# A change to a kernel

A Trainium2 kernel in raw Bass. Each change is traced through the code before it is run; then its result is given, and at the end why.

## The inputs

From the reference program:

~~~python
D_MODEL = 1024
BATCH = 1
SEQ = 1024
DEPTH = 1
N_META = 16
EPS = 1e-6
MLA_HEADS = 8
Q_LORA_RANK = 384
KV_LORA_RANK = 256
QK_NOPE_DIM = 128
QK_ROPE_DIM = 64
V_HEAD_DIM = 128
MLA_WIDTH = MLA_HEADS * V_HEAD_DIM
ROPE_THETA = 10000.0
Q_BLOCK = 128
HGRN_KEY_DIM = 128
HGRN_HEADS = D_MODEL // HGRN_KEY_DIM
HGRN_VAL_DIM = D_MODEL // HGRN_HEADS
HGRN_K_WIDTH = HGRN_HEADS * HGRN_KEY_DIM
HGRN_V_WIDTH = HGRN_HEADS * HGRN_VAL_DIM
CHUNK = 64
SUB_CHUNK = 16
N_SUB = CHUNK // SUB_CHUNK
HGRN_PAD = CHUNK - N_META
D_FF = -(-8 * D_MODEL // (3 * 256)) * 256
IN_SIZES = [Q_LORA_RANK, KV_LORA_RANK, QK_ROPE_DIM,
            HGRN_K_WIDTH, HGRN_K_WIDTH, HGRN_K_WIDTH, HGRN_V_WIDTH, HGRN_V_WIDTH,
            D_MODEL, D_MODEL]
IN_WIDTH = int(sum(IN_SIZES))
IN_SPLIT = [int(v) for v in np.cumsum(IN_SIZES)[:-1]]
kernel_name = "hybrid_mla_hgrn2_gated_encoder"
_drawn_inputs = setup_inputs
def setup_inputs(seed: int = 0) -> dict:
    key = jax.random.key(seed)
    ks = jax.random.split(key, 20)
    f32 = jnp.float32
    nrm = lambda k, shape, fan_in: jax.random.normal(k, shape, f32) * fan_in ** -0.5
    gain = lambda k, shape: 1.0 + 0.02 * jax.random.normal(k, shape, f32)
    return {
        "x": jax.random.normal(ks[0], (BATCH, SEQ, D_MODEL), f32),
        "meta_tokens": jax.random.normal(ks[1], (N_META, D_MODEL), f32),
        "g_mix_pre": gain(ks[2], (DEPTH, D_MODEL)),
        "w_in": nrm(ks[3], (DEPTH, D_MODEL, IN_WIDTH), D_MODEL),
        "g_cq": gain(ks[4], (DEPTH, Q_LORA_RANK)),
        "g_ckv": gain(ks[5], (DEPTH, KV_LORA_RANK)),
        "w_uq": nrm(ks[6], (DEPTH, Q_LORA_RANK, MLA_HEADS * (QK_NOPE_DIM + QK_ROPE_DIM)), Q_LORA_RANK),
        "w_ukv": nrm(ks[7], (DEPTH, KV_LORA_RANK, MLA_HEADS * (QK_NOPE_DIM + V_HEAD_DIM)), KV_LORA_RANK),
        "lb_logits": 0.1 * jax.random.normal(ks[8], (DEPTH + 1, 2, HGRN_K_WIDTH), f32),
        "g_hgrn": gain(ks[9], (DEPTH, HGRN_VAL_DIM)),
        "w_o": nrm(ks[10], (DEPTH, D_MODEL, D_MODEL), D_MODEL),
        "g_mix_post": gain(ks[11], (DEPTH, D_MODEL)),
        "g_ffn_pre": gain(ks[12], (DEPTH, D_MODEL)),
        "w_gate": nrm(ks[13], (DEPTH, D_MODEL, D_FF), D_MODEL),
        "w_up": nrm(ks[14], (DEPTH, D_MODEL, D_FF), D_MODEL),
        "w_down": nrm(ks[15], (DEPTH, D_FF, D_MODEL), D_FF),
        "g_ffn_post": gain(ks[16], (DEPTH, D_MODEL)),
    }
def setup_inputs(seed=0):
    import zlib
    import numpy as np
    out = dict(_drawn_inputs(seed))
    spreads = {}
    factors = {'meta_tokens': 2.798,
     'g_cq': 8.0,
     'g_ckv': 8.0,
     'lb_logits': 22.475,
     'g_hgrn': 25.128,
     'g_mix_post': 3.428,
     'g_ffn_pre': 3.474,
     'g_ffn_post': 17.473}
    for name, (base, spread) in spreads.items():
        noise = np.random.default_rng([zlib.crc32(name.encode()), seed]).standard_normal(out[name].shape)
        drawn = base * np.exp(spread * noise) if base else spread * noise
        out[name] = __import__('jax').numpy.asarray(drawn.astype(out[name].dtype))
    for name, factor in factors.items():
        out[name] = (out[name] * factor).astype(out[name].dtype)
    return out
~~~

## The kernel

This version passes the check below. Parts that the changes do not touch are left out, as marked.

~~~python
from contextlib import ExitStack
import numpy as np
import concourse.bass as bass
from concourse import mybir
F32 = mybir.dt.float32
F32R = mybir.dt.float32r
U32 = mybir.dt.uint32
ACT = mybir.ActivationFunctionType
ALU = mybir.AluOpType
AX = mybir.AxisListType
P = 128
D = 1024
SEQ = 1024
META = 16
L = SEQ + META
ROW = 64
LP = -(-L // ROW) * ROW
RAW = -(-6 * L // ROW) * ROW
EPS = 1e-6
KT = D // P
HEADS = 8
Q_RANK, KV_RANK, ROPE = 384, 256, 64
QT, KVT = Q_RANK // P, KV_RANK // P
# ... lines 24 to 30 left out
HALF = 512
# ... lines 32 to 36 left out
class At:
    def __init__(self, base, j=None, step=1):
        self.base, self.j, self.step = base, j, step
    def count(self, per, k, lag=0):
        n = (self.base - lag) * per + k
        return n if self.j is None else self.j * (per * self.step) + n
    def index(self):
        return self.base if self.j is None else self.j * self.step + self.base
class Signal:
    def __init__(self, sem, per):
        self.sem, self.per = sem, per
    def wait(self, eng, at, k, lag=0):
        n = at.count(self.per, k, lag)
        if at.j is None and n <= 0:
            return
        assert at.j is not None or n > 0
        eng.wait_ge(self.sem, n)
def three(pe, out, wh, wl, xh, xl, start, stop):
    pe.matmul(out, wh, xh, start=start, stop=False)
    pe.matmul(out, wh, xl, start=False, stop=False)
    return pe.matmul(out, wl, xh, start=False, stop=stop)
class Weights:
    def __init__(self, nc, t, sb):
        self.raw = sb("w_raw", [P, 2 * KT * P], F32)
# ... lines 61 to 63 left out
        self.hi, self.lo = (sb(f"w_{n}", [P, 2 * KT * P], F32R) for n in ("hi", "lo"))
        self.sem_in = [Signal(t.sem(f"w_in{i}"), 3 * 16) for i in range(2)]
        self.hi_done, self.lo_done = Signal(t.sem("w_hi_done"), 6), Signal(t.sem("w_lo_done"), 6)
# ... lines 67 to 78 left out
        def sb(name, shape, dt=F32):
            return c.enter_context(nc.sbuf_tensor(name, shape, dt))
# ... lines 81 to 94 left out
        bank = [c.enter_context(nc.psum_tensor(f"n_bank{i}", [P, HALF], F32)) for i in range(BANKS)]
        sum_bank = c.enter_context(nc.psum_tensor("n_sums", [P, HALF], F32))
        sem = t.sem
# ... lines 98 to 362 left out
        self.after = [sum(len(x) for x in chunks[:s + 1]) for s in range(6)]
# ... lines 364 to 395 left out
        def sb(name, shape, dt=F32):
            return c.enter_context(nc.sbuf_tensor(name, shape, dt))
        w_raw, w_hi, w_lo, w_in, w_hi_done, w_lo_done = weights.of_blocks()
        raw = {n: t.raw[:, s * L:s * L + (L if n == "ff" else SEQ)] for s, n in enumerate(IN_HGRN)}
# ... lines 400 to 415 left out
        bank = [c.enter_context(nc.psum_tensor(f"h_bank{i}", [P, HALF], F32)) for i in range(8)]
        ends_bank, in_bank, o_bank, u_bank = bank[4:8]
        def signal(name, per):
            return Signal(t.sem(name), per)
# ... lines 420 to 446 left out
        def place(dd, name, g=0):
# ... lines 448 to 802 left out
                def project(p, h, s):
                    made = projections(p)
                    w_lo_done.wait(pe, p, s + 1)
                    for i, (a, w) in enumerate(made.chunks[s]):
                        e = made.first(s) + i
                        same = [x for x in range(e) if made.banks[x] == made.banks[e]]
                        if same:
                            proj_copied.wait(pe, p, same[-1] + 1)
                        else:
                            last_use = max(x for x in range(N_PROJ) if OF_HEAD.banks[x] == made.banks[e])
                            proj_copied.wait(pe, p, last_use + 1, lag=1)
                        out = bank[made.banks[e]][:, 0:w]
                        for k in range(KT):
                            last = three(pe, out, w_hi[s % 2][:, k, :], w_lo[s % 2][:, k, :], hn_hi[:, k, a:a + w],
                                         hn_lo[:, k, a:a + w], k == 0, k == KT - 1)
                            if k == KT - 1:
                                last.then_inc(proj_done.sem, 1)
                            if h is not None:
                                for at, name, j in PE_STEPS:
                                    if at == e * KT + k:
                                        steps[name](h, j)
# ... lines 824 to 833 left out
def dram_block(x, i):
    return x[bass.ds(i, 1)].rearrange("a p k m -> (a p) k m")
LK = (TT + 1) * P
TAIL = HALF // 2
HEAD = L - TAIL
KEYS = [(0, 384), (384, HEAD - 384), (HEAD, TAIL)]
def key_at(a, w):
    a += LP - L if a >= HEAD else 0
    return slice(a, a + w)
STAGES = 3
class Latents:
    def __init__(self, t, weights, memory, semaphores):
        def sb(name, shape, dt=F32):
            return memory.enter_context(t.nc.sbuf_tensor(name, shape, dt))
        def signal(name, per):
            return Signal(semaphores.enter_context(t.nc.semaphore(name)), per)
        self.mixed_first = sb("mixed_first", [P, KT, HALF])
        with ExitStack() as place:
            self.mixed_parts = {x: place.enter_context(t.nc.sbuf_tensor(f"mixed_first_{x}", [P, KT, HALF], F32R))
# ... lines 853 to 859 stand in the diff
                        signal("aw_in", 16), signal("aw_hi_done", 1), signal("aw_lo_done", 1))
def latents(nc, t, lat):
    with ExitStack() as c:
        def sb(name, shape, dt=F32):
            return c.enter_context(nc.sbuf_tensor(name, shape, dt))
        stage = [sb(f"mv_stage{i}", [P, HALF]) for i in range(STAGES)]
        w_raw = [sb(f"lw_raw{i}", [P, KVT, HALF]) for i in range(2)]
        w_hi = [sb(f"lw_hi{i}", [P, KVT, HALF], F32R) for i in range(2)]
        w_lo = [sb(f"lw_lo{i}", [P, KVT, HALF], F32R) for i in range(2)]
        aw_raw, aw_hi, aw_lo, aw_in, aw_hi_done, aw_lo_done = lat.weights
        TILES = [("ckv", 0), ("ckv", 1), ("cq", 0), ("cq", 1), ("cq", 2)]
        width = {"ckv": L, "cq": SEQ, "kr": L}
        chunks = {"ckv": CHUNKS3, "cq": CHUNKS2}
        raw = {x: t.raw[:, s * L:s * L + width[x[0]]] for s, x in enumerate(LATENTS)}
        square = {x: sb(f"l_square_{x[0]}{x[1]}", [P, width[x[0]]]) for x in TILES}
        rs = {n: sb(f"rs_{n}", [P, width[n]]) for n in ("ckv", "cq")}
        hi, lo = ({n: lat.parts[n, x] for n in ("ckv", "cq")} for x in ("hi", "lo"))
        turned = sb("kr_turned", [P, L])
        bank = [c.enter_context(nc.psum_tensor(f"l_bank{i}", [P, HALF], F32)) for i in range(8)]
        sum_banks = {"cq": bank[3:5], "ckv": bank[5:8]}
        sem = t.sem
        w_in, table_in = [sem(f"lw_in{i}") for i in range(2)], sem("table_in")
        w_hi_done, w_lo_done = sem("lw_hi_done"), sem("lw_lo_done")
# ... lines 883 to 885 left out
        scaled, hi_done, lo_done = ([{n: sem(f"{e}_{n}") for n in width} for e in ("scaled", "hi_done", "lo_done")])
# ... lines 887 to 891 left out
        with nc.Block() as block:
# ... lines 893 to 897 left out
                sp.dma_start(aw_raw[:], t.d["w_head"][0]).then_inc(aw_in.sem, 16)
# ... lines 899 to 915 left out
            def _(act):
# ... lines 917 to 946 left out
                for u in range(len(units)):
                    value_copy(u)
                    if u % 2 and u // 2 < QT:
                        latent_hi("cq", u // 2)
                    if u == 2:
                        weight_hi(1)
# ... lines 953 to 959 stand in the diff
            @block.vector
            def _(dve):
                for x in BY_DVE:
                    dve.tensor_tensor(square[x][:], raw[x], raw[x], ALU.mult).then_inc(squared[x], 1)
                dve.wait_ge(table_in, 16)
                dve.tensor_tensor(turned[:], raw["kr", 0], lat.table[:], ALU.mult).then_inc(turned_done, 1)
                for n, tiles in (("ckv", KVT), ("cq", QT)):
# ... lines 967 to 969 left out
                    for i in range(tiles):
                        dve.wait_ge(hi_done[n], i + 1)
                        dve.wait_ge(scaled[n], i + 1)
                        dve.scalar_tensor_tensor(out=lo[n][:, i, 0:width[n]], in0=raw[n, i], scalar=t.gain(n, i),
                                                 in1=hi[n][:, i, 0:width[n]].bitcast(F32), op0=ALU.mult,
# ... lines 975 to 983 stand in the diff
                    for i in range(tiles):
# ... lines 985 to 1006 left out
def attention_heads(nc, t, weights, lat, used):
    with ExitStack() as c:
        def sb(name, shape, dt=F32):
            return c.enter_context(nc.sbuf_tensor(name, shape, dt))
        rec = [sb(f"rec{i}", [P, HALF]) for i in range(2)]
        mixed_second = sb("mixed_second", [P, HALF])
# ... lines 1013 to 1023 stand in the diff
        LAST = L - P
# ... lines 1025 to 1030 stand in the diff
        turned_lo = [sb(f"prob_lo{i}", [P, HALF], F32R) for i in range(RING)]
# ... lines 1032 to 1057 stand in the diff
                                                                            "p_done"))
        turn_done, p_hi, p_lo, pv_done = (signal(n, 2 * TILES) for n in ("turn_done", "p_hi", "p_lo", "pv_done"))
        gated, mix_done = signal("gated", 2), signal("mix_done", 2)
# ... lines 1061 to 1074 left out
        with nc.Block() as block:
            @block.sync
# ... lines 1077 to 1088 stand in the diff
                        sp.dma_start(v_raw[:, 0:TT, :], t.d_mv[:, 0:TT, bass.ts(hp, P)]).then_inc(v_in.sem, 16)
                        sp.dma_start(v_raw[META_AT:P, TT, :],
                                     t.d_mv[0:META, TT, bass.ts(hp, P)]).then_inc(v_in.sem, 16)
                    if h is not None:
                        hh = h.index()
                        for i in range(2):
                            mix_done.wait(sp, h, i + 1, lag=1)
                            cols = slice(i * HALF, (i + 1) * HALF)
                            sp.dma_start(gate[i][:], dram_head(t.d_ga, hh)[:, cols]).then_inc(gate_in[i].sem, 16)
                            sp.dma_start(rec[i][:], dram_head(t.d_r, hh)[:, cols]).then_inc(gate_in[i].sem, 16)
# ... lines 1099 to 1105 stand in the diff
                iterations(sp, both)
            @block.gpsimd
            def _(pool):
                pool.memset(minus_scale[:], -SM_SCALE).then_inc(cleared, 1)
# ... lines 1110 to 1122 stand in the diff
                    pool.tensor_tensor(v["lo", par][:], v_raw, v["hi", par][:].bitcast(F32), ALU.subtract
# ... lines 1124 to 1129 stand in the diff
                            else:
                                weights(p, 2)
                        if cur is not None and (p is not None or cur[1] == 0):
# ... lines 1133 to 1135 left out
                            pool.tensor_tensor(mixed(x, i), mixed(x, i), rec[i][:].unsqueeze(1), ALU.add
                                               ).then_inc(mix_done.sem, 1)
                iterations(pool, both)
            @block.scalar
            def _(act):
# ... lines 1141 to 1147 stand in the diff
                        par = p.base % 2
                        piece_done.wait(act, p, i + 1)
# ... lines 1150 to 1162 stand in the diff
                    pv_done.wait(act, p, 0, lag=1)
                    act.copy(v["hi", par][:], v_raw).then_inc(v_hi_done.sem, 1)
# ... lines 1165 to 1181 left out
                def split_high(k):
                    if k == 0:
                        piece_done.wait(act, At(HEADS - 1), NP_)
                    mix_done.wait(act, At(k), 1)
                    act.copy(lat.mixed_parts["hi"][:, k, :], lat.mixed_first[:, k, :]).then_inc(first_hi, 1)
                def segment(cur, nxt, p, which):
# ... lines 1188 to 1200 stand in the diff
                            if 2 * j + 3 < TILES:
# ... lines 1202 to 1204 left out
                        if j == 1 and p is not None:
                            if which == 0:
# ... lines 1207 to 1223 stand in the diff
                        return
                    for which, (cur, nxt) in enumerate(segments(p, h)):
                        segment(cur, nxt, p, which)
                iterations(act, both)
            @block.vector
# ... lines 1229 to 1256 stand in the diff
                    head_done.wait(dve, x, e + 1)
# ... lines 1258 to 1288 left out
                def split_low(k):
                    dve.wait_ge(first_hi, k + 1)
                    dve.tensor_tensor(lat.mixed_parts["lo"][:, k, :], lat.mixed_first[:, k, :],
                                      lat.mixed_parts["hi"][:, k, :].bitcast(F32), ALU.subtract).then_inc(first_lo, 1)
                def segment(cur, nxt, p, which):
                    last = p is None
# ... lines 1295 to 1305 stand in the diff
                        if cur is not None:
                            low(cur, 2 * j + 2)
                        if nxt is not None:
                            find_shift(nxt, j)
                        if cur is not None and 2 * j + 3 < TILES:
                            low(cur, 2 * j + 3)
                        if nxt is not None and j:
# ... lines 1313 to 1318 stand in the diff
                        h, i = cur
                        pv_done.wait(dve, h, (i + 1) * TILES)
                        gate_in[i].wait(dve, h, 32)
                        if i:
# ... lines 1323 to 1340 stand in the diff
                        begin(p)
# ... lines 1342 to 1346 left out
            def _(pe):
                def project(p, i):
                    _, first_w, n, of, a, w, out = PIECES[i]
                    if i == 0:
# ... lines 1351 to 1378 stand in the diff
                    qs = slice(j * P, (j + 1) * P)
                    for n, (q, k) in enumerate((("hi", "hi"), ("hi", "lo"), ("lo", "hi"))):
# ... lines 1381 to 1410 stand in the diff
                def turn(cur, k):
                    h, i = cur
                    p_lo.wait(pe, h, i * TILES + k - 1)
# ... lines 1414 to 1420 left out
                def multiply(cur, k, p=None):
                    h, i = cur
                    par = h.base % 2
# ... lines 1424 to 1431 stand in the diff
                          k == TILES - 1).then_inc(pv_done.sem, 1)
                def segment(cur, nxt, p, which):
# ... lines 1434 to 1444 stand in the diff
                        if cur is not None:
# ... lines 1446 to 1452 stand in the diff
                            multiply(cur, 2 * j + 1)
# ... lines 1454 to 1475 stand in the diff
                        return
                    for which, (cur, nxt) in enumerate(segments(p, h)):
# ... lines 1478 to 1480 left out
def output_and_ffn(nc, t, weights, mixed_first, mixed_out, last_mixed, last_rec):
    with ExitStack() as c:
        def sb(name, shape, dt=F32):
            return c.enter_context(nc.sbuf_tensor(name, shape, dt))
# ... lines 1485 to 1487 left out
        MP_ = KT // 2
        DIRECT = 4
# ... lines 1490 to 1494 left out
        w_raw, w_hi, w_lo = weights.blocks()
# ... lines 1496 to 1499 left out
        in_first = {x: sb(f"ffn_in0_{x}", [P, KT, HALF], F32R) for x in ("hi", "lo")}
# ... lines 1501 to 1507 left out
        in_second = {x: sb(f"ffn_in1_{x}", [P, KT, HALF], F32R) for x in ("hi", "lo")}
# ... lines 1509 to 1512 left out
        t_parts = {x: sb(f"t_{x}", [P, 4, MP_, HALF], F32R) for x in ("hi", "lo")}
        bank = [c.enter_context(nc.psum_tensor(f"f_bank{i}", [P, HALF], F32)) for i in range(8)]
# ... lines 1515 to 1558 left out
        sem = t.sem
        w_in = [sem(f"fw_in{i}") for i in range(2)]
        w_hi_done, w_lo_done, w_used = sem("fw_hi_done"), sem("fw_lo_done"), sem("fw_used")
        OUT_BLOCKS = 2 * KT
        TILES = 2 * DIRECT
# ... lines 1564 to 2019 left out
                    dve.tensor_tensor(in_second["lo"][:, k, :], mixed_raw[:, k, :], in_second["hi"][:, k, :].bitcast(F32),
                                      ALU.subtract).then_inc(m_lo, 1)
# ... lines 2022 to 2037 left out
                    dve.tensor_tensor(ffn_in[s]["lo"][:, m, :], n[s][:, m, :], ffn_in[s]["hi"][:, m, :].bitcast(F32),
                                      ALU.subtract).then_inc(n_lo, 1)
# ... lines 2040 to 2063 left out
                    dve.tensor_tensor(t_parts["lo"][:, i], t_raw[i], t_parts["hi"][:, i].bitcast(F32), ALU.subtract
                                      ).then_inc(t_lo_done, 1)
# ... lines 2066 to 2086 left out
                    dve.tensor_tensor(hidden("lo", s, f), hidden_raw(s, f), hidden("hi", s, f).bitcast(F32), ALU.subtract
                                      ).then_inc(hid_lo, 1)
# ... lines 2089 to 2286 left out
                def project(b, between=(None, None)):
                    s = b // KT
                    if b:
                        pe.wait_ge(w_lo_done, b)
                    if b >= 2:
                        pe.wait_ge(o_squared, b - 1)
                    for k in range(KT):
                        if b == KT:
                            pe.wait_ge(m_lo, k + 1)
                        last = three(pe, bank[b % 2][:], w_hi[b % 2][:, k, :], w_lo[b % 2][:, k, :],
                                     mixed[s]["hi"][:, k, :], mixed[s]["lo"][:, k, :], k == 0, k == KT - 1)
                        if k == between[0]:
                            between[1]()
                    last.then_inc(o_done, 1)
# ... lines 2301 to 2407 left out
    def sem(self, name):
        handle = self.sems.enter_context(self.nc.semaphore(name))
        self.taken.append(handle)
        return handle
# ... lines 2412 to 2414 left out
    def const(self, name):
        i = [n for n, _ in CONSTS].index(name)
        return self.consts[:, i * P:(i + 1) * P]
# ... lines 2418 to 2428 left out
    parts = [np.ones((P, P)), s == q, s % 64 == q % 64, s <= q, s > q]
    return np.ascontiguousarray(np.concatenate([np.asarray(x, np.float32) for x in parts], axis=1))
# ... lines 2431 to 2434 left out
    cos, sin = np.cos(ang), np.sin(ang)
    return np.ascontiguousarray(np.concatenate([cos, cos, -sin, sin], axis=0).astype(np.float32))
def bass_hybrid_encoder_layer(nc, d, out):
    with ExitStack() as ctx:
# ... lines 2439 to 2443 left out
        t.d_mixed = nc.dram_tensor("mixed", (HEADS, P, HALF), F32, kind="Internal").ap()
# ... lines 2445 to 2454 left out
        ctx.enter_context(nc.sbuf_tensor("to_row", [P, 40], F32))
        weights = Weights(nc, t, lambda name, shape, dt: ctx.enter_context(nc.sbuf_tensor(name, shape, dt)))
        with nc.sbuf_tensor("raw", [P, RAW], F32) as raw:
            t.raw = raw
            with nc.sbuf_tensor("hn_hi", [P, KT, LP], F32R) as hi, nc.sbuf_tensor("hn_lo", [P, KT, LP], F32R) as lo, \
# ... lines 2460 to 2472 left out
def moving_last(w, n, m):
    return np.asarray(w).reshape(n, P, m).transpose(1, 0, 2)
def lay_out(x, meta_tokens, g_mix_pre, w_in, g_cq, g_ckv, w_uq, w_ukv, lb_logits, g_hgrn, w_o, g_mix_post,
# ... lines 2476 to 2480 left out
    at = np.cumsum([0, Q_RANK, KV_RANK, ROPE] + [D] * 7)
# ... lines 2482 to 2485 left out
    swap = np.concatenate([np.arange(ROPE), np.arange(ROPE // 2, ROPE), np.arange(ROPE // 2)])
    kr = moving_last(w[:, col["kr"] + swap], KT, P)
# ... lines 2488 to 2497 stand in the diff
    a["w_v"] = w_v.reshape(P, KVT, 2, HALF).transpose(2, 0, 1, 3)
    tiles = lambda m, n, k: np.stack([moving_last(np.asarray(m)[:, i * P:(i + 1) * P], k, P) for i in range(n)])
# ... lines 2500 to 2506 left out
    a["gains"] = np.concatenate([
        columns(g_mix_pre[0], KT), columns(g_cq[0], QT), columns(g_ckv[0], KVT), columns(g_hgrn[0], 1),
# ... lines 2509 to 2514 stand in the diff
    from concourse.bass_utils import run_bass_kernel_spmd
# ... lines 2516 to 2523 left out
~~~

## The check

Each version is built for the chip and then run in the instruction-level simulator with its race detector on. The run must end, and the outputs must be finite and agree with the reference within bounds. A version can fail by a data race, a semaphore race, a deadlock, NaN or inf, wrong values, a read of memory that it has not written, or a refusal by the build. The simulator fills memory that was never written with NaN and refuses most reads of bytes that still belong to an earlier tile.

## Change 1, to the kernel above

~~~diff
--- before.py
+++ after.py
@@ -853,7 +853,9 @@
                                 for x in ("hi", "lo")}
         self.parts = {(n, x): sb(f"{n}_{x}", [P, k, w], F32R)
                       for n, k, w in (("cq", QT, SEQ), ("ckv", KVT, LK)) for x in ("hi", "lo")}
-        self.kr = sb("kr_pair", [P, LP], F32R)
+        self.kr = {"hi": sb("kr_hi", [P, LP], F32R)}
+        with ExitStack() as place:
+            self.kr["lo"] = place.enter_context(t.nc.sbuf_tensor("kr_lo", [P, LP], F32R))
         self.table = sb("rope_table", [P, LP])[:, 0:L]
         self.values_out = [semaphores.enter_context(t.nc.semaphore(f"mv_out{i}")) for i in range(STAGES)]
         self.weights = (*(x[0] for x in weights.blocks()),
@@ -953,7 +955,7 @@
                     if u == 6:
                         for x, (a, w) in enumerate(KEYS):
                             act.wait_ge(folded, x + 1)
-                            act.copy(lat.kr[:, key_at(a, w)], bank[x][:, 0:w]).then_inc(hi_done["kr"], 1)
+                            act.copy(lat.kr["hi"][:, key_at(a, w)], bank[x][:, 0:w]).then_inc(hi_done["kr"], 1)
                     if u == 8:
                         act.wait_ge(aw_in.sem, 16)
                         act.copy(aw_hi[:], aw_raw[:]).then_inc(aw_hi_done.sem, 1)
@@ -975,9 +977,9 @@
                                                  op1=ALU.subtract).then_inc(lo_done[n], 1)
                 for x, (a, w) in enumerate(KEYS):
                     dve.wait_ge(hi_done["kr"], x + 1)
-                    low = slice(P - ROPE, P)
-                    dve.tensor_tensor(lat.kr[low, key_at(a, w)], bank[x][low, 0:w],
-                                      lat.kr[low, key_at(a, w)].bitcast(F32), ALU.subtract).then_inc(lo_done["kr"], 1)
+                    dve.tensor_tensor(lat.kr["lo"][:, key_at(a, w)], bank[x][:, 0:w],
+                                      lat.kr["hi"][:, key_at(a, w)].bitcast(F32), ALU.subtract
+                                      ).then_inc(lo_done["kr"], 1)
             @block.tensor
             def _(pe):
                 for n, tiles in (("ckv", KVT), ("cq", QT)):
@@ -1013,11 +1015,10 @@
         both_parts = ("hi", "lo")
         cq, ckv = ({x: lat.parts[n, x] for x in both_parts} for n in ("cq", "ckv"))
         kr = lat.kr
-        table = lat.table
         w_raw, w_hi, w_lo, w_in, w_hi_done, w_lo_done = lat.weights
         q_nope = {(x, i): sb(f"q_nope_{x}{i}", [P, HALF], F32R) for x in both_parts for i in range(2)}
         gate, *rope_parts = weights.halves_of_second()
-        q_rope = {(x, i): rope_parts[n][i] for n, x in enumerate(both_parts) for i in range(2)}
+        q_rope = {(b, i): rope_parts[b][i] for b in range(2) for i in range(2)}
         q_turned = sb("q_turned", [P, HALF])
         k_nope = {(x, i): sb(f"k_nope_{x}{i}", [P, LP], F32R) for x in both_parts for i in range(2)}
         TILES, QS = TT + 1, HALF // P
@@ -1025,6 +1026,7 @@
         META_AT = P - META
         v_raw = t.raw[:, QS * L:QS * L + TILES * P].rearrange("p (k m) -> p k m", k=TILES)
         v = {(x, i): sb(f"v_{x}{i}", [P, TILES, P], F32R) for x in both_parts for i in range(2)}
+        q_swapped = t.raw[:, QS * L + TILES * P:QS * L + TILES * P + HALF]
         prob = [t.raw[:, 0:QS * L].rearrange("p (j k) -> p j k", j=QS), sb("prob1", [P, QS, L])]
         RING = 3
         turned_hi = [sb(f"prob_hi{i}", [P, HALF], F32R) for i in range(RING)]
@@ -1032,26 +1034,39 @@
         top, top_tail, shift = ([sb(f"{n}{i}", [P, QS]) for i in range(2)] for n in ("top", "top_tail", "shift"))
         sums, sums_tail, inv = ([sb(f"{n}{i}", [P, QS]) for i in range(2)] for n in ("sums", "sums_tail", "inv"))
         minus_scale = sb("minus_scale", [P, 1])
+        q_raw = sb("q_raw", [P, HALF])
+        turn_table = [sb(f"turn_table{i}", [P, SEQ]) for i in range(2)]
         def mixed(h, i):
             return mixed_second[:].unsqueeze(1) if i else lat.mixed_first[:, bass.ds(h.index(), 1), :]
         s_bank = [c.enter_context(nc.psum_tensor(f"a_scores{i}", [P, 2 * HALF], F32)) for i in range(2)]
         bank = [c.enter_context(nc.psum_tensor(f"a_bank{i}", [P, HALF], F32)) for i in range(4)]
         tail_bank, turn_bank, o_bank = bank[0], bank[1:3], bank[3]
         first, second = s_bank[0][:, 0:HALF], s_bank[0][:, HALF:2 * HALF]
-        PIECES = [("k", 2 * QT, KVT, ckv, a, w, out) for (a, w), out in zip(KEYS, (first, second, tail_bank[:]))]
-        for i in range(2):
-            PIECES.append((f"nope{i}", 0, QT, cq, i * HALF, HALF, first))
-            PIECES.append((f"rope{i}", QT, QT, cq, i * HALF, HALF, second))
+        K, NOPE, ROPES = (first_w for first_w in (QT, 0, QT + KVT))
+        keys_of = [("k", K, KVT, ckv, a, w, out) for (a, w), out in zip(KEYS, (first, first, tail_bank[:]))]
+        nope_of = [("nope", NOPE, QT, cq, i * HALF, HALF, second) for i in range(2)]
+        PIECES = [keys_of[0], nope_of[0], keys_of[1], keys_of[2], nope_of[1]]
         NP_ = len(PIECES)
-        OF_SEGMENT = (range(5), range(5, 7))
-        BY_ACT = [i for i, piece in enumerate(PIECES) if not piece[0].startswith("rope")]
+        OF_SEGMENT = (range(4), range(4, 5))
+        SWAPS = [slice(i * ROPE // 2, (i + 1) * ROPE // 2) for i in range(4)]
+        ROWS = [slice(b * ROPE, (b + 1) * ROPE) for b in range(2)]
+        def even(p):
+            return p is not None and p.base % 2 == 0
+        def pair(p):
+            return At(p.base // 2, p.j, 1)
+        def after(p):
+            return At(p.base + 1, p.j, p.step)
+        def width_of(p):
+            return KT if even(p) else QT + KVT
         def signal(name, per):
             return Signal(t.sem(name), per)
         cleared = t.sem("attention_cleared")
         v_in, v_hi_done, v_lo_done = signal("av_in", 32), signal("av_hi_done", 1), signal("av_lo_done", 1)
-        piece_done, piece_hi, piece_read = (signal("a_piece", NP_), signal("a_piece_hi", len(BY_ACT)),
-                                            signal("a_read", NP_))
-        fold_done, fold_hi, fold_lo = signal("fold_done", 2), signal("fold_hi", 2), signal("fold_lo", 2)
+        piece_done, piece_hi, piece_read = (signal(n, NP_) for n in ("a_piece", "a_piece_hi", "a_read"))
+        rope_done, rope_raw, rope_cos, rope_swapped = (signal("rope_done", 2), signal("rope_raw", 2),
+                                                       signal("rope_cos", 2), signal("rope_swapped", 8))
+        rope_added, rope_hi, rope_lo = signal("rope_added", 2), signal("rope_hi", 4), signal("rope_lo", 4)
+        turns_in = t.sem("turns_in")
         head_done, s_done = signal("s_head_done", 2 * QS), signal("s_done", 2 * QS)
         top_done, shift_done = signal("top_done", 4 * QS), signal("shift_done", 2 * QS)
         exp_done, sum_done, inv_done, p_done = (signal(n, 2 * QS) for n in ("exp_done", "sum_done", "inv_done",
@@ -1077,12 +1092,14 @@
             def _(sp):
                 for s in used:
                     sp.sem_clear(s)
+                for i in range(2):
+                    sp.dma_start(turn_table[i][:], t.d["turns"][i]).then_inc(turns_in, 16)
                 def both(p, h):
                     if p is not None:
                         v_hi_done.wait(sp, p, 1, lag=1)
                         v_lo_done.wait(sp, p, 1, lag=1)
                         if p.j is None and p.base == 0:
-                            sp.wait_ge(cleared, 4)
+                            sp.wait_ge(cleared, 2)
                             for n, out in enumerate(lat.values_out):
                                 sp.wait_ge(out, 16 * len(range(n, 2 * (TT + 1), STAGES)))
                         hp = p.index()
@@ -1099,7 +1116,9 @@
                     if p is not None:
                         w_hi_done.wait(sp, p, 1)
                         w_lo_done.wait(sp, p, 1)
-                        sp.dma_start(w_raw[:], dram_block(t.d["w_head"], p.index() + 1)).then_inc(w_in.sem, 16)
+                        n = width_of(after(p))
+                        sp.dma_start(w_raw[:, 0:n, :], dram_block(t.d["w_head"], p.index() + 1)[:, 0:n, :]
+                                     ).then_inc(w_in.sem, 16)
                     if p is not None and h is not None:
                         mix_done.wait(sp, h, 2)
                         sp.dma_start(dram_head(t.d_mixed, hh), mixed_second[:]).then_inc(mixed_out.sem, 16)
@@ -1110,13 +1129,20 @@
                 pool.wait_ge(cleared, 1)
                 pool.memset(v_raw[:, TT, :], 0.0).then_inc(cleared, 1)
                 pool.wait_ge(cleared, 2)
-                for half in range(2):
-                    pool.memset(q_rope["lo", half][ROPE:P, :].bitcast(F32), 0.0).then_inc(cleared, 1)
-                pool.wait_ge(cleared, 4)
+                pool.wait_ge(turns_in, 32)
                 def weights(at, k):
                     w_hi_done.wait(pool, at, k)
-                    pool.tensor_tensor(w_lo[:], w_raw[:], w_hi[:].bitcast(F32), ALU.subtract
+                    n = width_of(after(at))
+                    pool.tensor_tensor(w_lo[:, 0:n, :], w_raw[:, 0:n, :], w_hi[:, 0:n, :].bitcast(F32), ALU.subtract
                                        ).then_inc(w_lo_done.sem, 1)
+                def swap(p, half):
+                    rope_raw.wait(pool, pair(p), half + 1)
+                    rope_added.wait(pool, pair(p), half)
+                    for to, rows in enumerate(SWAPS):
+                        src = SWAPS[to ^ 1]
+                        pool.tensor_tensor(q_swapped[rows, :], q_raw[src, :],
+                                           turn_table[1][src, half * HALF:(half + 1) * HALF], ALU.mult
+                                           ).then_inc(rope_swapped.sem, 1)
                 def values(p):
                     par = p.base % 2
                     v_hi_done.wait(pool, p, 1)
@@ -1124,6 +1150,8 @@
                                        ).then_inc(v_lo_done.sem, 1)
                 def both(p, h):
                     for which, (cur, nxt) in enumerate(segments(p, h)):
+                        if even(p):
+                            swap(p, which)
                         if p is not None:
                             if which == 0:
                                 values(p)
@@ -1141,7 +1169,9 @@
                 def weights(at, k):
                     w_in.wait(act, at, 16 * k)
                     piece_done.wait(act, at, NP_ * (k - 1))
-                    act.copy(w_hi[:], w_raw[:]).then_inc(w_hi_done.sem, 1)
+                    rope_done.wait(act, pair(at), 2)
+                    n = width_of(after(at))
+                    act.copy(w_hi[:, 0:n, :], w_raw[:, 0:n, :]).then_inc(w_hi_done.sem, 1)
                 def piece(p, i):
                     name, _, _, _, a, w, src = PIECES[i]
                     if name == "k":
@@ -1150,13 +1180,19 @@
                         s_done.wait(act, p, 0, lag=1)
                         act.copy(k_nope["hi", par][:, key_at(a, w)], src[:, 0:w]).then_inc(piece_hi.sem, 1)
                         return
-                    half = int(name[-1])
+                    half = a // HALF
                     s_done.wait(act, p, (half + 1) * QS, lag=1)
                     piece_done.wait(act, p, i + 1)
                     act.copy(q_nope["hi", half][:], src).then_inc(piece_hi.sem, 1)
-                def fold_high(p, half):
-                    fold_done.wait(act, p, half + 1)
-                    act.copy(q_rope["hi", half][:], o_bank[:]).then_inc(fold_hi.sem, 1)
+                def raw_rope(p, half):
+                    rope_done.wait(act, pair(p), half + 1)
+                    rope_swapped.wait(act, pair(p), 4 * half)
+                    act.copy(q_raw[:], o_bank[:]).then_inc(rope_raw.sem, 1)
+                def rope_high(p, half):
+                    rope_added.wait(act, pair(p), half + 1)
+                    for b in range(2):
+                        s_done.wait(act, p, (half + 1) * QS, lag=2 - b)
+                        act.copy(q_rope[b, half][ROWS[b], :], q_turned[ROWS[b], :]).then_inc(rope_hi.sem, 1)
                 def values(p):
                     par = p.base % 2
                     v_in.wait(act, p, 32)
@@ -1188,13 +1224,12 @@
                     last = p is None
                     if p is not None:
                         for i in OF_SEGMENT[which]:
-                            if i in BY_ACT:
-                                piece(p, i)
+                            piece(p, i)
+                    if even(p):
+                        raw_rope(p, which)
                     if cur is not None:
                         high(cur, 0)
                         high(cur, 1)
-                    if p is not None:
-                        fold_high(p, which)
                     for j in range(QS):
                         if cur is not None:
                             high(cur, 2 * j + 2)
@@ -1207,17 +1242,22 @@
                                 values(p)
                             else:
                                 weights(p, 2)
+                        if j == 2 and even(p):
+                            rope_high(p, which)
                         if last:
                             split_high(which * QS + j)
                 def begin(p):
-                    for i in BY_ACT:
+                    raw_rope(p, 0)
+                    for i in range(NP_):
                         piece(p, i)
+                    rope_high(p, 0)
+                    raw_rope(p, 1)
                     values(p)
-                    for half in range(2):
-                        fold_high(p, half)
                     weights(p, 2)
                     for j in range(QS):
                         softmax((p, 0), j)
+                        if j == 2:
+                            rope_high(p, 1)
                 def both(p, h):
                     if h is None:
                         begin(p)
@@ -1229,28 +1269,31 @@
             def _(dve):
                 def piece(p, i):
                     name, _, _, _, a, w, src = PIECES[i]
-                    if i in BY_ACT:
-                        piece_hi.wait(dve, p, BY_ACT.index(i) + 1)
+                    piece_hi.wait(dve, p, i + 1)
                     if name == "k":
                         par = p.base % 2
                         dve.tensor_tensor(k_nope["lo", par][:, key_at(a, w)], src[:, 0:w],
                                           k_nope["hi", par][:, key_at(a, w)].bitcast(F32),
                                           ALU.subtract).then_inc(piece_read.sem, 1)
                         return
-                    half = int(name[-1])
-                    if name.startswith("nope"):
-                        dve.tensor_tensor(q_nope["lo", half][:], src, q_nope["hi", half][:].bitcast(F32),
-                                          ALU.subtract).then_inc(piece_read.sem, 1)
-                    else:
-                        piece_done.wait(dve, p, i + 1)
-                        fold_done.wait(dve, p, half)
-                        dve.tensor_tensor(q_turned[:], src, table[:, a:a + w],
-                                          ALU.mult).then_inc(piece_read.sem, 1)
-                def fold_low(p, half):
-                    fold_hi.wait(dve, p, half + 1)
-                    dve.tensor_tensor(q_rope["lo", half][0:ROPE, :], o_bank[0:ROPE, :],
-                                      q_rope["hi", half][0:ROPE, :].bitcast(F32), ALU.subtract
-                                      ).then_inc(fold_lo.sem, 1)
+                    half = a // HALF
+                    dve.tensor_tensor(q_nope["lo", half][:], src, q_nope["hi", half][:].bitcast(F32),
+                                      ALU.subtract).then_inc(piece_read.sem, 1)
+                def rope_by_cos(p, half):
+                    rope_done.wait(dve, pair(p), half + 1)
+                    rope_lo.wait(dve, pair(p), 2 * half)
+                    dve.tensor_tensor(q_turned[:], o_bank[:], turn_table[0][:, half * HALF:(half + 1) * HALF],
+                                      ALU.mult).then_inc(rope_cos.sem, 1)
+                def rope_add(p, half):
+                    rope_swapped.wait(dve, pair(p), 4 * (half + 1))
+                    rope_cos.wait(dve, pair(p), half + 1)
+                    dve.tensor_tensor(q_turned[:], q_turned[:], q_swapped, ALU.add).then_inc(rope_added.sem, 1)
+                def rope_low(p, half):
+                    for b in range(2):
+                        rope_hi.wait(dve, pair(p), 2 * half + b + 1)
+                        dve.tensor_tensor(q_rope[b, half][ROWS[1 - b], :], q_turned[ROWS[b], :],
+                                          q_rope[b, half][ROWS[b], :].bitcast(F32), ALU.subtract
+                                          ).then_inc(rope_lo.sem, 1)
                 def find_top(nxt, j):
                     x, i = nxt
                     e = i * QS + j
@@ -1295,11 +1338,11 @@
                     if p is not None:
                         for i in OF_SEGMENT[which]:
                             piece(p, i)
+                    if even(p):
+                        rope_by_cos(p, which)
                     if cur is not None:
                         low(cur, 0)
                         low(cur, 1)
-                    if p is not None:
-                        fold_low(p, which)
                     for j in range(QS):
                         if nxt is not None:
                             find_top(nxt, j)
@@ -1313,6 +1356,10 @@
                             normalize(nxt, j - 1)
                         if nxt is not None and j == QS - 1:
                             normalize(nxt, j)
+                        if even(p) and j == 1:
+                            rope_add(p, which)
+                        if even(p) and j == QS - 1:
+                            rope_low(p, which)
                         if last:
                             split_low(which * QS + j)
                     if cur is not None:
@@ -1323,18 +1370,24 @@
                             mixed_out.wait(dve, h, 16, lag=1)
                         dve.tensor_tensor(mixed(h, i), o_bank[:].unsqueeze(1), gate[i][:].unsqueeze(1), ALU.mult
                                           ).then_inc(gated.sem, 1)
-                dve.wait_ge(cleared, 4)
+                dve.wait_ge(cleared, 2)
+                dve.wait_ge(turns_in, 32)
                 def begin(p):
+                    rope_by_cos(p, 0)
                     for i in range(NP_ - 1):
                         piece(p, i)
-                    fold_low(p, 0)
+                    rope_add(p, 0)
                     piece(p, NP_ - 1)
-                    fold_low(p, 1)
+                    rope_low(p, 0)
+                    rope_by_cos(p, 1)
                     for j in range(QS):
                         find_top((p, 0), j)
                         find_shift((p, 0), j)
                         if j:
                             normalize((p, 0), j - 1)
+                        if j == 1:
+                            rope_add(p, 1)
+                    rope_low(p, 1)
                     normalize((p, 0), QS - 1)
                 def both(p, h):
                     if h is None:
@@ -1351,28 +1404,28 @@
                         w_lo_done.wait(pe, p, 1)
                         exp_done.wait(pe, p, QS - 1, lag=1)
                     elif i == 2:
+                        piece_read.wait(pe, p, 1)
+                    elif i == 3:
                         exp_done.wait(pe, p, QS, lag=1)
-                    elif i == 3:
-                        piece_read.wait(pe, p, 1)
                     elif i == 4:
+                        exp_done.wait(pe, p, 2 * QS - 1, lag=1)
                         piece_read.wait(pe, p, 2)
-                    elif i == 5:
-                        exp_done.wait(pe, p, 2 * QS - 1, lag=1)
-                        piece_read.wait(pe, p, 4)
-                    elif i == 6:
-                        piece_read.wait(pe, p, 5)
                     for k in range(n):
                         last = three(pe, out[:, 0:w], w_hi[:, first_w + k, :], w_lo[:, first_w + k, :],
                                      of["hi"][:, k, a:a + w], of["lo"][:, k, a:a + w], k == 0, k == n - 1)
                     last.then_inc(piece_done.sem, 1)
-                def fold(p, half, cur):
-                    piece_read.wait(pe, p, 5 + 2 * half)
-                    fold_lo.wait(pe, p, half)
+                def project_rope(p, half, cur):
+                    w_lo_done.wait(pe, p, 1)
                     if cur is not None:
                         h, i = cur
                         gated.wait(pe, h, i)
-                    pe.matmul(o_bank[:], t.const("fold"), q_turned[:], start=True, stop=True
-                              ).then_inc(fold_done.sem, 1)
+                    rope_raw.wait(pe, pair(p), half)
+                    rope_cos.wait(pe, pair(p), half)
+                    cols = slice(half * HALF, (half + 1) * HALF)
+                    for k in range(QT):
+                        last = three(pe, o_bank[:], w_hi[:, ROPES + k, :], w_lo[:, ROPES + k, :], cq["hi"][:, k, cols],
+                                     cq["lo"][:, k, cols], k == 0, k == QT - 1)
+                    last.then_inc(rope_done.sem, 1)
                 def nope_terms(nxt, j, out, a, w):
                     x, i = nxt
                     par = x.base % 2
@@ -1381,30 +1434,34 @@
                         pe.matmul(out, q_nope[q, i][:, qs], k_nope[k, par][:, key_at(a, w)], start=(n == 0), stop=False)
                 def rope_terms(nxt, j, out, a, w):
                     x, i = nxt
-                    qs = slice(j * P, (j + 1) * P)
-                    pe.matmul(out, q_rope["hi", i][:, qs], kr[:, key_at(a, w)], start=False, stop=False)
-                    return pe.matmul(out, q_rope["lo", i][:, qs], kr[:, key_at(a, w)], start=False, stop=True)
+                    q = q_rope[x.base % 2, i][:, j * P:(j + 1) * P]
+                    pe.matmul(out, q, kr["hi"][:, key_at(a, w)], start=False, stop=False)
+                    return pe.matmul(out, q, kr["lo"][:, key_at(a, w)], start=False, stop=True)
                 def parts_of(j):
                     return ((s_bank[j % 2][:, 0:HALF], 0, HALF), (s_bank[j % 2][:, HALF:HEAD], HALF, HEAD - HALF))
                 def score_head(nxt, j, p):
                     x, i = nxt
                     exp_done.wait(pe, x, i * QS + j - 1)
                     if j == 0:
-                        if p is not None:
-                            piece_read.wait(pe, p, 7 if i == 0 else 5)
+                        if p is None:
+                            piece_read.wait(pe, x, NP_)
                         else:
-                            piece_read.wait(pe, x, 4 + 2 * i)
+                            piece_read.wait(pe, p, 3 if i else 4)
                     parts = parts_of(j)
-                    for part in parts:
-                        nope_terms(nxt, j, *part)
+                    nope_terms(nxt, j, *parts[0])
+                    if j == 0 and i == 0:
+                        piece_read.wait(pe, x, NP_)
+                    nope_terms(nxt, j, *parts[1])
                     if j == 0:
-                        fold_lo.wait(pe, x, i + 1)
+                        rope_lo.wait(pe, pair(x), 2 * i + 2)
                     for part in parts:
                         last = rope_terms(nxt, j, *part)
                     last.then_inc(head_done.sem, 1)
-                def score_tail(nxt, j):
+                def score_tail(nxt, j, p):
                     x, i = nxt
                     exp_done.wait(pe, x, i * QS + j)
+                    if j == 0 and p is not None:
+                        piece_read.wait(pe, p, 4)
                     part = (tail_bank[:, j % 2 * TAIL:(j % 2 + 1) * TAIL], HEAD, TAIL)
                     nope_terms(nxt, j, *part)
                     rope_terms(nxt, j, *part).then_inc(s_done.sem, 1)
@@ -1424,8 +1481,9 @@
                     if k == 0:
                         v_lo_done.wait(pe, h, 1)
                         gated.wait(pe, h, i)
-                        if p is not None:
-                            fold_lo.wait(pe, p, i + 1)
+                        if even(p):
+                            rope_raw.wait(pe, pair(p), i + 1)
+                            rope_cos.wait(pe, pair(p), i + 1)
                     p_lo.wait(pe, h, i * TILES + k + 1)
                     three(pe, o_bank[:], v["hi", par][:, k, :], v["lo", par][:, k, :],
                           turned_hi[k % RING][:], turned_lo[k % RING][:], k == 0,
@@ -1434,11 +1492,11 @@
                     if p is not None:
                         for i in OF_SEGMENT[which]:
                             project(p, i)
+                    if even(p):
+                        project_rope(p, which, cur)
                     if cur is not None:
                         turn(cur, 0)
                         turn(cur, 1)
-                    if p is not None:
-                        fold(p, which, cur)
                     for j in range(QS):
                         if nxt is not None:
                             score_head(nxt, j, p)
@@ -1446,7 +1504,7 @@
                             turn(cur, 2 * j + 2)
                             multiply(cur, 2 * j, p)
                         if nxt is not None:
-                            score_tail(nxt, j)
+                            score_tail(nxt, j, p)
                         if cur is not None:
                             if 2 * j + 3 < TILES:
                                 turn(cur, 2 * j + 3)
@@ -1454,22 +1512,13 @@
                     if cur is not None:
                         multiply(cur, TILES - 1)
                 def begin(p):
-                    for i in range(NP_ - 1):
+                    project_rope(p, 0, None)
+                    for i in range(NP_):
                         project(p, i)
-                    fold(p, 0, None)
-                    project(p, NP_ - 1)
-                    first_part, second_part = parts_of(0)
-                    piece_read.wait(pe, p, NP_ - 1)
-                    nope_terms((p, 0), 0, *first_part)
-                    fold(p, 1, None)
-                    nope_terms((p, 0), 0, *second_part)
-                    for part in (first_part, second_part):
-                        last = rope_terms((p, 0), 0, *part)
-                    last.then_inc(head_done.sem, 1)
-                    score_tail((p, 0), 0)
-                    for j in range(1, QS):
+                    project_rope(p, 1, None)
+                    for j in range(QS):
                         score_head((p, 0), j, p)
-                        score_tail((p, 0), j)
+                        score_tail((p, 0), j, p)
                 def both(p, h):
                     if h is None:
                         begin(p)
@@ -2488,10 +2537,12 @@
     a["w_hgrn"] = np.stack([block(n, h) for h in range(HEADS) for n in IN_HGRN]
                            + [kr if n == "kr" else block(n, i) for n, i in LATENTS])
     uq, ukv = np.asarray(w_uq[0]), np.asarray(w_ukv[0])
+    pair = np.arange(ROPE)
+    rope_of = lambda h: np.concatenate([h * (P + ROPE) + P + pair, (h + 1) * (P + ROPE) + P + pair])
     a["w_head"] = np.stack([np.concatenate([
         moving_last(uq[:, h * (P + ROPE):h * (P + ROPE) + P], QT, P),
-        moving_last(uq[:, h * (P + ROPE) + P + swap], QT, P),
-        moving_last(ukv[:, h * 2 * P:h * 2 * P + P], KVT, P)], axis=1) for h in range(HEADS)]
+        moving_last(ukv[:, h * 2 * P:h * 2 * P + P], KVT, P),
+        moving_last(uq[:, rope_of(h - h % 2)], QT, P)], axis=1) for h in range(HEADS)]
         + [moving_last(np.asarray(w_o[0])[:, 0:P], KT, P)])
     w_v = np.concatenate([moving_last(ukv[:, h * 2 * P + P:h * 2 * P + 2 * P], KVT, P)
                                for h in range(HEADS)], axis=2)
@@ -2509,6 +2560,8 @@
         columns(g_mix_post[0], KT), columns(g_ffn_pre[0], KT), columns(g_ffn_post[0], KT),
         np.full((P, 1), EPS, np.float32)], axis=1)
     a["consts"], a["rope"] = constants(), rope_table()
+    cos, sin = a["rope"][0:ROPE // 2, 0:SEQ], a["rope"][P - ROPE // 2:, 0:SEQ]
+    a["turns"] = np.stack([np.concatenate([cos] * 4), np.concatenate([sin, -sin] * 2)])
     return {k: np.ascontiguousarray(v) for k, v in a.items()}
 def kernel(**inputs):
     import concourse.bacc as bacc
~~~

### Trace

1. Hunks, in order.
- `Latents`: `kr` becomes `kr["hi"]` and `kr["lo"]`, each [P, LP] F32R; `kr["lo"]` is allocated inside an `ExitStack` that closes at once.
- `latents`: ACT copies into `kr["hi"]`; DVE writes `kr["lo"]` on all partitions.
- `attention_heads` set-up: `q_rope[b, i]` keyed by head parity; new `q_swapped` (in `t.raw`), `q_raw`, `turn_table`; 5 `PIECES`; `rope_*` signals counted per `pair(p)`; `turns_in`.
- SP: two table loads, `cleared` 4 to 2, weight load of width `width_of`.
- POOL: memsets of `q_rope` removed, `swap` added.
- ACT: `raw_rope`, `rope_high` replace `fold_high`; `weights` waits on `rope_done`.
- DVE: `rope_by_cos`, `rope_add`, `rope_low` replace `fold_low`.
- PE: `project_rope` into `o_bank`, new piece waits, `rope_terms` on `kr["hi"]`, `kr["lo"]`.
- Host: `w_head` reordered to nope, keys, rope pair; `turns` added.

2. Is `kr["lo"]` overlapped once its place is freed? The next allocation is `self.table = sb("rope_table", [P, LP])`, same size: LP = 1088, 4352 bytes. If the freed bytes are reused, the table and `kr["lo"]` alias. The table's printed reader is `dve.tensor_tensor(turned[:], raw["kr", 0], lat.table[:], ...)`. The write of `kr["lo"]` waits on `hi_done["kr"]`, which follows `act.wait_ge(folded, x + 1)`. The matmul that increments `folded` is left out, so its dependence on `turned_done` is not visible. `table = lat.table` is removed from `attention_heads`, so no later printed read of the table remains.

3. Shapes and indices. `K, NOPE, ROPES` = 3, 0, 5, matching the host order: nope 0..2, keys 3..4, rope 5..7. `width_of` gives 8 for even heads, 5 for odd. After head 7, `after(p)` is even, so the `w_o` block gets all 8. `q_swapped` starts at 4·1040 + 9·128 = 5312 and ends at 5824, below RAW = 6272. `t.d["turns"]` depends on how `d` is declared, which is left out.

4. Rotation values. `turns[1]` rows are sin, −sin, sin, −sin. For `to` = 0, `src` is rows 32..63: x2·(−sin) lands on rows 0..31. For `to` = 1: x1·sin lands on rows 32..63. Adding x·cos gives x1·cos − x2·sin and x2·cos + x1·sin, the same as the old fold of [x1, x2, x2, x1] by [cos, cos, −sin, sin]. `q_rope[b]` holds hi on `ROWS[b]` and lo on `ROWS[1 - b]`. The fold constant `s % 64 == q % 64` duplicates the key on both halves, so `rope_terms` sums (hi + lo)·kr_hi + (hi + lo)·kr_lo. All 128 rows of `q_rope` are written, so the removed memsets are not needed, and `cleared` reaches 2 from the two remaining ones.

5. Operand legality. `swap` runs on POOL with SBUF operands only; both inputs start on `src`, the output on another quadrant. In `rope_low` both inputs start on `ROWS[b]` and the output on `ROWS[1 - b]`. The Trainium skill, VectorE page, says the compiler compares the start partitions of the SBUF inputs, and those agree in both. On a partition-shifted output from GpSimd the Trainium skill does not say; this stays open. `rope_by_cos` and the `kr["lo"]` write each take one PSUM input.

6. Deadlock in `begin`? PE `project_rope(p, 0)` raises `rope_done` to 1. ACT `raw_rope` and DVE `rope_by_cos` follow; POOL `swap(p, 0)` raises `rope_swapped` to 4. DVE does pieces 0..3, `rope_add` (1), piece 4, then `rope_low`, waiting on `rope_hi` 1, 2 from ACT `rope_high`, which comes after ACT's piece 4. PE `project(4)` needs only `piece_read` 2. `project_rope(p, 1)` needs `rope_raw` 1 and `rope_cos` 1, both given. ACT `weights(p, 2)` waits on `rope_done` 2, reached. ACT `rope_high(p, 1)` after `softmax` 2 needs `rope_add(p, 1)`, issued at DVE j = 1; its `swap(p, 1)` depends on `segments`, which is left out.

7. `o_bank` between `project_rope` and its readers. `raw_rope` is `rope_done.wait(act, pair(p), half + 1)`, `rope_swapped.wait(act, pair(p), 4 * half)`, then `act.copy(q_raw[:], o_bank[:])`. `rope_by_cos` is `rope_done.wait(dve, pair(p), half + 1)`, `rope_lo.wait(dve, pair(p), 2 * half)`, then `dve.tensor_tensor(q_turned[:], o_bank[:], ...)`. For head 0, half 0: ACT waits on `rope_done` ≥ 1 and `rope_swapped` ≥ 0, the latter skipped by `n <= 0`. DVE waits on `rope_done` ≥ 1 and `rope_lo` ≥ 0, skipped likewise. Both calls stand first in their engine's `begin`.

8. Does anything order those two reads? `rope_raw` is waited on by POOL and PE only; `rope_cos` by PE and DVE's `rope_add` only. Neither ACT nor DVE waits on the other's read. Both cover the whole bank, [128, 512] fp32, all four quadrants, and one increment releases both. The Trainium skill, PSUM page, states that two engines on one bank and quadrant at once raise `PSUM_COLLISION`, a ScalarE read against a VectorE read included. The removed code kept them apart: `fold_low` waited on `fold_hi` before reading `o_bank`. That wait left with the block and has no replacement. This is an unordered pair on the first head, repeated for each half of heads 2, 4, 6.

9. Reuse of SBUF staging. `q_raw` rewrite: pair 1, half 0 waits on `rope_swapped` 8, all earlier swaps. `q_swapped` rewrite waits on `rope_added` = 2·pair + half. `q_turned` rewrite waits on `rope_lo` = 4·pair + 2·half, and each `rope_lo` follows its `rope_hi`, so ACT's read is covered too. `rope_add` waits on `rope_cos` on its own engine.

10. `q_rope` overwrite. For p = 2, half 0: b = 0 waits on `s_done` ≥ 0·8 + 4, head 0's first half; b = 1 waits on 8 + 4 = 12, head 1's first half. Half 1 waits on 8 and 16. The PE reader waits on `rope_lo` 2i + 2 of `pair(x)`: head 3, i = 1 needs 4 + 4 = 8, the last of pair 1.

11. Piece banks. Piece 2 reuses `first` after `piece_read` 1; piece 4 reuses `second` after `piece_read` 2. DVE's `piece` waits on `piece_hi` i + 1, so ACT and DVE reads of the same piece are ordered. `score_head` at j = 0 overwrites `first` after `piece_read` 3 or 4, and `second` after `NP_` when i = 0. `score_tail` waits on 4 before writing `tail_bank`. `multiply` at k = 0 waits on both `rope_raw` and `rope_cos` at i + 1 before rewriting `o_bank`.

12. Weights. ACT's overwrite of `w_hi` waits on the pieces and on `rope_done` 2 of the pair; POOL's `w_lo` follows `w_hi_done`. The first call's arguments are left out. Space grows by 10 KiB for `q_raw` and the tables; the total cannot be formed from the printed lines.

13. Weighing. The unordered ScalarE and VectorE reads of `o_bank` in step 8 lack an ordering on every schedule and come at the very start of attention. The aliasing of step 2 and the shifted GpSimd output of step 5 would come earlier but are only possible, not shown. Values, counts and progress close. The forecast is a PSUM bank conflict on `a_bank3` between `raw_rope` and `rope_by_cos`.

Verdict before the run: it fails with a data race (chance of passing: 27 in 100).

### Result

The version failed with a data race.

~~~text
PsumBankConflict: PSUM bank conflict (core 0): DVE READ(a_bank3) and the earlier Activation READ(a_bank3) both use PSUM bank 7, partitions 0-31, and nothing orders them: the earlier instruction is Activation instruction #612 and engine DVE is only synchronized with Activation instructions through #611.
Prior Instruction I-5632 : ACT TensorCopy wait:S[rope_done]>=1 out=[dt.float32@q_raw_set:[[512, 128], [1, 512]]] in=[dt.float32@a_bank3_set:[[512, 128], [1, 512]]]  update:S[rope_raw]++1
Current Instruction I-6264 : DVE TensorTensor wait:S[rope_done]>=1 out=[dt.float32@q_turned_set:[[512, 128], [1, 512]]] in=[dt.float32@a_bank3_set:[[512, 128], [1, 512]], dt.float32@turn_table0_set:[[1024, 128], [1, 512]]] op=AluOpType.mult  update:S[rope_cos]++1
~~~

## Trying a fix

Step 8 found it: Activation #612 is `raw_rope`'s `act.copy`, the DVE TensorTensor is `rope_by_cos`, both released by `rope_done>=1` on `a_bank3`, bank 7. The missing edge must run between them; waiting on `rope_raw` supplies it, and that signal already implies `rope_done`.

~~~diff
--- before.py
+++ after.py
@@ -1281,5 +1281,5 @@
                                       ALU.subtract).then_inc(piece_read.sem, 1)
                 def rope_by_cos(p, half):
-                    rope_done.wait(dve, pair(p), half + 1)
+                    rope_raw.wait(dve, pair(p), half + 1)
                     rope_lo.wait(dve, pair(p), 2 * half)
                     dve.tensor_tensor(q_turned[:], o_bank[:], turn_table[0][:, half * HALF:(half + 1) * HALF],
~~~

`rope_raw` counts two per pair, so `half + 1` names exactly the ACT copy of the same half, on every pair. `raw_rope` needs only `rope_done` and earlier swaps, never the `rope_cos` of its own half, so no cycle appears in `begin` or `segment`. `project_rope` and `multiply` still wait for both reads. The remaining risk is a fault hidden behind this one, such as the shifted Pool output or the left-out `segments`. Chance of passing: 79 in 100.

The patched version failed with a data race.

~~~text
RaceCondition: Serialization hazard (Pool instruction with Q7 core 2 reading SBUF partitions 32-47 then Pool instruction with Q7 core 0 reading SBUF partitions 32-47): the earlier instruction is Pool instruction #28 and engine Pool is only synchronized with Pool instructions through #27 when the current instruction issues; two Q7 cores both reading, or both writing, the same 16 SBUF partitions at the same time can corrupt data and hang the Pool engine (seen on trn2 hardware). Make the Pool engine wait for the earlier instruction's completion before it issues the current one.
Earlier instruction:
I-5527 :  PL TensorTensor wait:S[av_hi_done]>=1 out=[dt.float32r@v_lo0_set:[[1152, 128], [1, 1152]]] in=[dt.float32@raw_set+4160:[[6272, 128], [1, 1152]], dt.float32@v_hi0_set:[[1152, 128], [1, 1152]]] op=AluOpType.subtract  update:S[av_lo_done]++1
Current instruction:
[cut]
~~~

### A second try, on top of the first

The `a_bank3` conflict is gone; a fault hidden behind it shows. Pool #28, `values(p)`'s subtract, spans 128 partitions, so core 2 reads 32-47. The current instruction is cut; most likely it is the first of `swap(p, 1)`, whose `src` is 32-63: counted from its start, core 0 reads 32-47. Pool is synchronized through #27 only, because `swap` waits on `rope_raw` and `rope_added`, neither behind `v_lo_done`. Change 1's short operands set this off. The four swaps agree among themselves: cores 0 and 1 always hold the same halves. Every passage between a swap and a full-height instruction is open, also `swap(p, 1)` to `weights`, and the `mix_done` addition to the next swap. A repair makes Pool await each one's own completion count.

~~~diff
--- before.py
+++ after.py
@@ -1136,4 +1136,5 @@
                     pool.tensor_tensor(w_lo[:, 0:n, :], w_raw[:, 0:n, :], w_hi[:, 0:n, :].bitcast(F32), ALU.subtract
                                        ).then_inc(w_lo_done.sem, 1)
+                    w_lo_done.wait(pool, at, k)
                 def swap(p, half):
                     rope_raw.wait(pool, pair(p), half + 1)
@@ -1144,4 +1145,5 @@
                                            turn_table[1][src, half * HALF:(half + 1) * HALF], ALU.mult
                                            ).then_inc(rope_swapped.sem, 1)
+                    rope_swapped.wait(pool, pair(p), 4 * (half + 1))
                 def values(p):
                     par = p.base % 2
@@ -1149,4 +1151,5 @@
                     pool.tensor_tensor(v["lo", par][:], v_raw, v["hi", par][:].bitcast(F32), ALU.subtract
                                        ).then_inc(v_lo_done.sem, 1)
+                    v_lo_done.wait(pool, p, 1)
                 def both(p, h):
                     for which, (cur, nxt) in enumerate(segments(p, h)):
@@ -1164,4 +1167,5 @@
                             pool.tensor_tensor(mixed(x, i), mixed(x, i), rec[i][:].unsqueeze(1), ALU.add
                                                ).then_inc(mix_done.sem, 1)
+                            mix_done.wait(pool, x, i + 1)
                 iterations(pool, both)
             @block.scalar
~~~

Each new wait follows the Pool instruction that raises its semaphore, so it adds no dependence on another engine and cannot close a cycle. The counts match the other waiters: four per swap, one value split per head, `k` for weights as in `w_hi_done`, `i + 1` for `mix_done`. Every printed swap boundary is then ordered. Risks are the left-out lines that set `x` and `i`, and a further hidden fault in later heads or in the values. Chance of passing: 80 in 100.

The patched version passed the check.

The run confirms both orders together; no hunk of the last patch ran alone, and the patched version was not run on a chip. The second cause's "Every passage ... is open" is false: in `begin`, `raw_rope(p, 1)` waits for four `rope_swapped` before `values`. The next pair's `project_rope` likewise orders `weights`, making `w_lo_done.wait(pool, at, k)` surplus. The current instruction is cut; of the printed Pool instructions only the first one of a `swap`, with `src` 32-63, has core 0 read partitions 32-47. The lines that set `x` and `i` are left out. Both faults are cured; the waits also order neighbours that are both full-height, such as `values` and the `mix_done` addition, which this rule does not ask for.

## Why change 1 failed

The first rule is in the Trainium skill, "PSUM — Partial Sum Buffer": two engines may not access one bank and 32-partition quadrant at once, read against read included. Before the change both engines also read `o_bank`, but `fold_hi.wait(dve, p, half + 1)` put `fold_low` behind ScalarE's copy.

The second fault rests on how Pool shares out its work. In a compute instruction the Q7 cores are counted from the start partition of the operand. Consecutive Pool instructions are no barrier between cores (the Trainium skill, "GPSIMD Engine Reference"). A 32-row operand that starts at partition 32 and a 128-row one that starts at 0 can therefore put cores 0 and 2 on partitions 32-47 at the same time. Before the change the short Pool instructions printed were the `q_rope` memsets, and `pool.wait_ge(cleared, 4)` closed them off.

Both faults can do harm on a chip: by the PSUM page, overlapping reads raise `PSUM_COLLISION` (status 1004) and mostly return wrong data; two cores on the same partitions can corrupt data and hang Pool. This kernel was not run on one.

The trace in hindsight. Steps 7 and 8 decided the first failure: they named both reads, the shared wait on `rope_done` ≥ 1 and the lost `fold_hi` wait. No step found the second. Step 5 looked at the start partitions of `swap` without asking which Q7 core serves them, and step 9 followed its buffers, not the Pool instructions around it; so "Values, counts and progress close" in step 13 left a Pool ordering unexamined.

Steps 2, 3, 6 and 12 rested partly on left-out lines: the increment of `folded`, the declaration of `d`, `segments`, and the space total. Step 12 is wrong to call the arguments of the first `weights` call left out: `begin` prints `weights(p, 2)`, and `latents` prints the earlier copy into `aw_hi`. The patched version keeps the partition-shifted GpSimd output of step 5 and the `kr["lo"]` allocation of step 2, and the check passed with both.

To carry over. When a change lets two engines access one PSUM bank and quadrant, two reads included, check that one access is ordered after the other's completion, or that one engine reads an SBUF copy instead; a shared wait on the matmul's semaphore does not separate two readers. When operands of two Pool compute instructions start at different partitions, check whether different Q7 cores would read, or write, the same 16 partitions; if so, the later instruction must be ordered after the earlier one's completion, by a wait or an explicit drain on Pool, or through another engine.
